# A change to a kernel

A Trainium2 kernel in raw Bass. Each change is traced through the code before it is run; then its result is given, and at the end why.

## The inputs

From the reference program:

~~~python
D_MODEL = 1024
BATCH = 1
SEQ = 512
DEPTH = 2
N_MIXERS = 2
PLE_DIM = 256
CONV_DIM = D_MODEL
CONV_WIDTH = 31
HEAD_DIM = 64
HEADS_PER_GROUP = 8
DILATION_GROUPS = ((128, 1), (512, 4), (2048, 16))
N_GROUPS = len(DILATION_GROUPS)
QKV_DIM = N_GROUPS * HEADS_PER_GROUP * HEAD_DIM
ATTN_OUT_DIM = HEADS_PER_GROUP * HEAD_DIM
BLOCK = 128
ROPE_THETA = 500000.0
ROT_DIM = HEAD_DIM // 4
EPS = 1e-6
NEG_INF = -1e30
N_CONV_LAYERS = (DEPTH + 1) // 2
N_ATTN_LAYERS = DEPTH // 2
OUT_SCALE = (2.0 * DEPTH) ** -0.5
PLE_SCALE = 0.5
DEPTH_2 = 1
CHUNK = 64
ATT_HEADS = 8
ATT_KV_HEADS = 2
ATT_HEAD_DIM = 64
IDX_HEADS = 8
IDX_HEAD_DIM = 64
TOPK_MAX = 256
Q_BLOCK = 128
MLSTM_HEADS = 4
MLSTM_QK_DIM = 64
MLSTM_V_DIM = 128
CONV_WIDTH_2 = 4
MIX_A = ATT_HEADS * ATT_HEAD_DIM
MIX_B = MLSTM_HEADS * MLSTM_V_DIM
D_FF = 2816
D_IN = sum(SPLIT_WIDTHS)
_drawn_inputs = setup_inputs
def setup_inputs(seed=0):
    out = dict(first_inputs(seed))
    for name, value in second_inputs(seed + 1).items():
        if name != "x":
            out[name + "_2"] = value
    return out
def setup_inputs(seed=0):
    import zlib
    import numpy as np
    out = dict(_drawn_inputs(seed))
    spreads = {}
    factors = {'norm_g': 7.191,
     'conv_dw_b': 5.406,
     'conv_ln_g': 8.0,
     'conv_ln_b': 8.0,
     'attn_q_norm': 8.0,
     'attn_k_norm': 8.0,
     'ple_norm_g': 33.731,
     'ffn1_norm_2': 5.276,
     'mix_norm_2': 3.849,
     'q_norm_2': 94.389,
     'k_norm_2': 92.637,
     'idx_k_norm_2': 112.232,
     'conv_b_2': 28.871,
     'b_i_2': 200.0,
     'b_f_2': 39.472,
     'm_head_norm_2': 64.0,
     'ffn2_norm_2': 23.702}
    for name, (base, spread) in spreads.items():
        noise = np.random.default_rng([zlib.crc32(name.encode()), seed]).standard_normal(out[name].shape)
        drawn = base * np.exp(spread * noise) if base else spread * noise
        out[name] = __import__('jax').numpy.asarray(drawn.astype(out[name].dtype))
    for name, factor in factors.items():
        out[name] = (out[name] * factor).astype(out[name].dtype)
    return out
~~~

## The kernel

This version passes the check below. Parts that the changes do not touch are left out, as marked.

~~~python
from collections import defaultdict
from contextlib import ExitStack, contextmanager
import numpy as np
import concourse.bass as bass
from concourse import mybir
P = 128
S = 512
# ... lines 8 to 14 stand in the diff
CONV_W = 31
D_FF = 2816
FF = D_FF // P
HEAD = 64
GROUPS = 3
# ... lines 20 to 30 left out
for _name, _n in (("norm_g0", 8), ("norm_g1", 8), ("ple_g0", 8), ("ple_g1", 8), ("taps", 8 * 32), ("ln_g", 8),
# ... lines 32 to 37 left out
CONSTS = {"ident": 0, "ones": 128, "head_ones": 256, "diag_block": 384, "diag_causal": 512}
NCONST = 640
N_TILES = 32 + 4 + 8 + 8 + 40 + 4 + 8 + (2 * FF + 24) + 40 + 8 + 8 + (2 * FF + 24)
READS = (8, 8, 8, 8, 40, 4, 8, FF, 8, 28, 16, 4, 8, FF, 8)
TILES = (32, 4, 8, 8, 40, 4, 8, 2 * FF, 24, 28, 16, 4, 8, 2 * FF, 24)
# ... lines 43 to 49 stand in the diff
DIAG = (1,) * KC
PE_TAPS = [tuple(range(2, 2 * 8 + 1, 2)) if n == 1 else tuple(range(2, 31, 2)) + (29,) for n in DIAG]
DVE_TAPS = [tuple(t for t in range(CONV_W) if t not in taps) for taps in PE_TAPS]
CONV0 = [sum(3 + n for n in DIAG[:c]) for c in range(KC + 1)]
PAD = 32
class Counts:
    def __init__(self):
        self.n, self.rate, self.i = defaultdict(int), {}, None
    def at(self, sem, off=0):
        v = self.n.get(sem, 0) + off
        if self.i is not None and self.rate.get(sem, 0):
            if v <= 0 and not isinstance(sem, str):
                raise ValueError(f"a wait in a loop against {v}: {sem.name}")
            return self.i * self.rate[sem] + v
        return v
    def up(self, sem, by=1):
        self.n[sem] = self.n.get(sem, 0) + by
        return self.at(sem)
    @contextmanager
    def repeat(self, eng, times, rates):
        before = dict(self.n)
# ... lines 71 to 75 left out
        made = {s: v - before.get(s, 0) for s, v in self.n.items() if v != before.get(s, 0)}
        if made != {s: r for s, r in rates.items() if r}:
            raise ValueError("rates: " + str({(s if isinstance(s, str) else s.name): r for s, r in made.items()}))
        for s, r in made.items():
# ... lines 80 to 82 left out
SUM_SLOT = {t + 1: n for n, t in enumerate(QK_TILES)}
# ... lines 84 to 94 left out
FILL_NO = {u: n for n, u in enumerate(FILL)}
SIGMOIDS_AT = 9
RAW_TILES = 3
SPARSE_UNITS = [(c, half, b) for b in range(NQ) for c in range(4) for half in range(2)]
TIMES = {"chunk": 4 * len(QK_TILES), "unit": 4 * UNITS}
def build(nc, weights, x_in, ple_in, pos_in, params_in, consts_in, masks_in, out, spill):
    ctx = ExitStack()
    with ctx:
# ... lines 103 to 110 left out
        H_hi, H_lo = scope(("H_hi", [P, KC, S], F32R), ("H_lo", [P, KC, S], F32R))
# ... lines 112 to 115 left out
        w_raw = sb("w_raw", [P, RING, D])
        w_hi = sb("w_hi", [P, RING, D], F32R)
        w_lo = sb("w_lo", [P, RING, D], F32R)
# ... lines 119 to 126 left out
        ps = ctx.enter_context(nc.psum_tensor("ps", [P, 8, S], F32))
# ... lines 128 to 134 left out
        with ExitStack() as s_first:
            ex, at_C, at_S = [s_first.enter_context(nc.sbuf_tensor(n, [P, S], F32)) for n in ("ex", "at_C", "at_S")]
            G_hi, G_lo, pl_P1 = scope(("G_hi", [P, KC, S], F32R), ("G_lo", [P, KC, S], F32R),
# ... lines 138 to 147 left out
            (at_raw, at_pair, at_mask, at_T, at_SG, at_Sm, at_PT, at_st, at_Yh, at_Yl, at_V) = scope(
# ... lines 149 to 151 left out
                ("at_Yh", [P, 4, S], F32R), ("at_Yl", [P, 4, S], F32R), ("at_V", [P, 6, S], F32))
            at_vT = tmp[:, 1, :]
        mid_hi, mid_lo = scope(("mid_hi", [P, FF, S], F32R), ("mid_lo", [P, FF, S], F32R))
        m_hi, m_lo = scope(("m_hi", [P, KC, S], F32R), ("m_lo", [P, KC, S], F32R))
        with ExitStack() as s_mix:
            def keep(n, sh, dt):
                return s_mix.enter_context(nc.sbuf_tensor(n, sh, dt))
            N_hi, N_lo = keep("N_hi", [P, KC, S], F32R), keep("N_lo", [P, KC, S], F32R)
# ... lines 160 to 163 left out
            with ExitStack() as s_ml:
                ml_U, ml_k, ml_m, ml_h, ml_EB, ml_cT = [s_ml.enter_context(nc.sbuf_tensor(n, sh, F32)) for n, sh in (
# ... lines 166 to 172 left out
        landed = [sem(f"landed{i}") for i in range(RING)]
# ... lines 174 to 179 left out
        lo_done = sem("lo_done")
        tile_done = sem("tile_done")
        read_out = sem("read_out")
# ... lines 183 to 202 left out
        split_hi = sem("split_hi")
        split_lo = sem("split_lo")
# ... lines 205 to 246 left out
                if v and s not in (tile_done, read_out, "prep", "tile") and s not in landed:
# ... lines 248 to 293 left out
        def bank_of(tile):
            return tile % 4
# ... lines 296 to 300 left out
        def _(sp):
# ... lines 302 to 307 left out
            with sp.Fori(1, n_tiles // RING) as i:
                for u in range(RING):
                    sp.wait_ge(lo_done, RING * i + u - RING + 1)
                    sp.dma_start(w_raw[:, u, :], weights[RING * i + u]).then_inc(landed[u], 16)
            for n in range(n_tiles // RING * RING, n_tiles + AHEAD):
                sp.wait_ge(lo_done, n - RING + 1)
                sp.dma_start(w_raw[:, n % RING, :], weights[n % N_TILES]).then_inc(landed[n % RING], 16)
            for m in range(KC):
                sp.wait_ge(read_out, READ0[LAST] + m + 1)
# ... lines 317 to 324 left out
        def _(act):
# ... lines 326 to 332 left out
            def prep():
                n = k.n.get("prep", 0)
                s = n % RING
                act.wait_ge(landed[s], k.up(landed[s], 16))
                if n >= RING:
                    act.wait_ge(tile_done, k.at("prep", 1 - RING))
                copy(w_hi[:, s, :], w_raw[:, s, :]).then_inc(hi_done, 1)
                k.up("prep")
            def prep_rates(tiles, **more):
                return {"prep": tiles, **{landed[s]: 4 * tiles for s in range(RING)}}
# ... lines 343 to 350 left out
            def guess(bank, scale, made=None, times=1):
                made = x_totalled if made is None else made
                act.wait_ge(made, k.up(made, times))
# ... lines 354 to 356 left out
                act.activation(r0[:, :], r0[:, :], ACT.Exp, scale=-0.5).then_inc(r0_done, 1)
                k.up(r0_done)
            def guess_var():
                act.wait_ge(var_done, k.up(var_done))
                link(act.activation(r0[:, :], var[:, :], ACT.Ln))
                act.activation(r0[:, :], r0[:, :], ACT.Exp, scale=-0.5).then_inc(r0_done, 1)
# ... lines 363 to 371 left out
            def new_x(m, n, hi, gain, made):
                act.wait_ge(made, k.up(made))
                if hi is not None:
                    for j in range(m, m + n):
                        act.activation(hi[:, j, :], X[:, j, :], ACT.Copy, scale=col(gain, j)).then_inc(split_hi, 1)
                        k.up(split_hi)
                square_x(m, n)
            def split(dst, src_slot=None, src=None):
                act.wait_ge(tmp_done, k.up(tmp_done))
                copy(dst, tmp[:, src_slot, :] if src is None else src).then_inc(split_hi, 1)
                k.up(split_hi)
            def norm():
                logs()
                guess(4, 1.0 / D)
                for c in range(KC):
                    split(H_hi[:, c, :], c % 2)
            def ple(hi, gain):
                prep()
                logs()
                guess(4, 1.0 / D)
                for u in range(KC):
                    k.up(tile_done)
                    act.wait_ge(read_out, k.up(read_out))
                    act.activation(sq[:, u % 2, :], tmp[:, u % 2, :], ACT.Sigmoid).then_inc(gated, 1)
                    k.up(gated)
                    if u < KC - 1:
                        prep()
                    new_x(u, 1, hi, gain, x_new)
            def adds_to_x(parts, hi, gain, squared=True, between=None, keep=False):
                for u in range(KC):
                    if between is not None:
                        between(u)
                    for _ in range(parts):
                        prep()
                    if squared:
                        new_x(u, 1, hi, gain, read_out)
                    if keep:
                        act.dma_start(spill[:, u:u + 1, :], X[:, u:u + 1, :]).then_inc(x_kept, 16)
            def ffn_up():
                logs()
                guess(4, 1.0 / D)
                with k.repeat(act, FF // 2, {scaled: 2, tmp_done: 2, gated: 2, split_hi: 2, **prep_rates(4)}) as i:
                    for j in range(2):
# ... lines 415 to 420 left out
                        copy(chunk(mid_hi, 2 * i + j), tmp[:, j:j + 1, :]).then_inc(split_hi, 1)
# ... lines 422 to 439 left out
            for c in range(KC):
                split(H_hi[:, c, :], c % 2)
# ... lines 442 to 447 left out
            for c in range(KC):
                act.wait_ge(tile_done, k.up(tile_done, 2))
# ... lines 450 to 458 left out
                act.wait_ge(tile_done, k.up(tile_done))
# ... lines 460 to 463 left out
                k.up(tile_done, DIAG[c])
# ... lines 465 to 468 left out
            def projected(t):
                act.wait_ge(tile_done, k.up(tile_done))
# ... lines 471 to 490 left out
            for c in range(KC + 1):
# ... lines 492 to 496 left out
                if c:
                    split(H_hi[:, c - 1, :], src=cv_Y[:, c - 1, :])
# ... lines 499 to 507 left out
            begin(k, 2)
            def angles(u):
                if u == 6:
                    act.wait_ge(angles_done, 2)
# ... lines 512 to 517 stand in the diff
            ple(H_hi, "norm_g1")
            stage_end(act, "act", k, 3)
            begin(k, 4)
            act.wait_ge(spilled, 32)
            act.dma_start(at_mask[:, :, :], masks_in).then_inc(mask_loaded, 16)
            k.up(dve_out)
            normed = k.n[n_done]
            for c in range(5):
                a = c - 1
                for j in range(SLOTS):
# ... lines 528 to 546 left out
                    if v is not None:
# ... lines 548 to 553 left out
                    if j == 0 and a >= 1:
                        split(at_Yh[:, a - 1, :], 0)
                    if c < 4:
                        k.up(tile_done)
# ... lines 558 to 563 left out
                        elif j % 3 == 2:
                            pass
                        else:
                            act.wait_ge(tile_done, k.at(tile_done))
# ... lines 568 to 580 left out
            split(at_Yh[:, 3, :], 0)
# ... lines 582 to 585 left out
            for m in range(4):
                prep()
                new_x(2 * m, 2, G_hi, "ple_g1", read_out)
            stage_end(act, "act", k, 5)
            begin(k, 6)
            ple(H_hi, "ffn1")
# ... lines 592 to 597 left out
            adds_to_x(3, H_hi, "mix", keep=True)
# ... lines 599 to 604 left out
            for c in range(KC):
                split(N_hi[:, c, :], c % 2)
# ... lines 607 to 609 left out
            k.up(tile_done, RAW_TILES)
            k.up(read_out, RAW_TILES)
# ... lines 612 to 617 left out
            for t in range(13):
                if t == 2:
                    act.wait_ge(small_turned, 1)
                    act.activation(IW[:, :, :], ps[:, 4, :].rearrange("p (b r) -> p b r", r=P)[:, :, 0:8],
                                   ACT.Copy, scale=(HEAD ** -0.5) * (8 ** -0.5)).then_inc(small_copied, 1)
# ... lines 623 to 625 left out
                    link(act.activation(ml_m[:, 0, :], ml_m[:, 0, :], ACT.Exp, scale=-1.0))
# ... lines 627 to 646 left out
                if t >= RAW_TILES:
# ... lines 648 to 651 left out
                    act.wait_ge(tile_done, k.up(tile_done))
                    copy(first_out(t), ps[:, bank_of(TILES0[9] + t), :]).then_inc(read_out, 1)
# ... lines 654 to 667 left out
            for s_ in range(15):
# ... lines 669 to 698 left out
                if s_ < len(MIX_TILES):
                    prep()
                    act.wait_ge(tile_done, k.up(tile_done))
# ... lines 702 to 719 left out
            for u in range(32):
# ... lines 721 to 725 left out
                if u - 1 in FILL and FILL[u - 1][0] != "pb":
                    kind, n = FILL[u - 1]
                    act.wait_ge(tile_done, k.at(tile_done))
# ... lines 729 to 743 left out
                if u in FILL:
                    prep()
                    k.up(tile_done)
# ... lines 747 to 756 left out
            for m in range(4):
                prep()
                act.wait_ge(tmp_done, k.up(tmp_done))
                copy(m_hi[:, 2 * m:2 * m + 2, :], mb[:, 2 * m:2 * m + 2, :]).then_inc(split_hi, 1)
# ... lines 761 to 765 left out
            adds_to_x(1, H_hi, "ffn2")
# ... lines 767 to 771 left out
            adds_to_x(3, None, None, squared=False)
            stage_end(act, "act", k, 14)
        @block.vector
        def _(dve):
# ... lines 776 to 780 left out
            def prep():
                n = k.n.get("prep", 0)
                s = n % RING
                dve.wait_ge(hi_done, k.up(hi_done))
                dve.tensor_tensor(w_lo[:, s, :], w_raw[:, s, :], w_hi[:, s, :].bitcast(F32), ALU.subtract)\
                    .then_inc(lo_done, 1)
                k.up("prep")
            def prep_rates(tiles):
                return {"prep": tiles, hi_done: tiles}
            def newton(bank, scale, to, made=None, times=1, read=None):
                k.up(x_totalled if made is None else made, times)
                dve.wait_ge(r0_done, k.up(r0_done))
                moved = dve.tensor_scalar(var[:, :], ps[:, bank, :], scale, EPS, ALU.mult, ALU.add)
                if read is None:
                    link(moved)
                else:
                    moved.then_inc(read, 1)
# ... lines 798 to 804 left out
            def head_var(bank):
                dve.wait_ge(sq_used, k.up(sq_used))
                dve.scalar_tensor_tensor(var[:, :], ps[:, bank, :], 1.0 / HEAD, ex[:, :], ALU.mult, ALU.add)\
# ... lines 808 to 821 left out
            def split_x(m, n, hi, lo, gain):
                if hi is not None:
                    for j in range(m, m + n):
                        dve.wait_ge(split_hi, k.up(split_hi))
                        dve.scalar_tensor_tensor(lo[:, j, :], X[:, j, :], col(gain, j), hi[:, j, :].bitcast(F32),
                                                 ALU.mult, ALU.subtract).then_inc(split_lo, 1)
                        k.up(split_lo)
                sum_x(n)
            def add_x(m, n, src, scale, made):
                dve.scalar_tensor_tensor(X[:, m:m + n, :], src, scale, X[:, m:m + n, :], ALU.mult, ALU.add)\
                    .then_inc(made, 1)
                dve.wait_ge(made, k.up(made))
            def split(dst, src, hi):
                dve.wait_ge(split_hi, k.up(split_hi))
                dve.tensor_tensor(dst, src, hi.bitcast(F32), ALU.subtract).then_inc(split_lo, 1)
                k.up(split_lo)
            def normed(gain, hi=H_hi, lo=H_lo, between=()):
                for c in range(KC + 1):
                    if c < KC:
                        if c >= 2:
                            dve.wait_ge(split_lo, k.at(split_lo))
                        dve.scalar_tensor_tensor(tmp[:, c % 2, :], X[:, c, :], col(gain, c), rx[:, :], ALU.mult,
                                                 ALU.mult).then_inc(tmp_done, 1)
                        k.up(tmp_done)
                    if c:
                        split(lo[:, c - 1, :], tmp[:, (c - 1) % 2, :], hi[:, c - 1, :])
                    if c in between:
                        between[c]()
            def ple(pl_P, hi, lo, gain):
                prep()
                newton(4, 1.0 / D, rx)
                link(dve.memset(var[:, :], 0.0))
                for u in range(KC):
                    if u:
                        prep()
                    v = u % 2
                    dve.wait_ge(tile_done, k.up(tile_done))
                    dve.tensor_tensor(tmp[:, v, :], ps[:, bank_of(k.n["prep"] - AHEAD - 1), :], rx[:, :], ALU.mult)\
                        .then_inc(read_out, 1)
                    k.up(read_out)
                    if u:
                        split_x(u - 1, 1, hi, lo, gain)
                    dve.wait_ge(gated, k.up(gated))
# ... lines 865 to 871 stand in the diff
                    for _ in range(parts):
                        prep()
                    if u and squared:
                        split_x(u - 1, 1, hi, lo, gain)
                    if between is not None:
# ... lines 877 to 882 stand in the diff
            def ffn_up():
                newton(4, 1.0 / D, rx)
                with k.repeat(dve, FF // 2, {scaled: 2, read_out: 2, tmp_done: 2, gated: 2, split_hi: 2, split_lo: 2,
                                             tile_done: 4, **prep_rates(4)}) as i:
                    for j in range(2):
                        prep()
                        dve.wait_ge(tile_done, k.up(tile_done))
                        dve.tensor_tensor(sq[:, j, :], ps[:, bank_of(k.n["prep"] - AHEAD - 1), :], rx[:, :],
# ... lines 891 to 893 left out
                        dve.wait_ge(tile_done, k.up(tile_done))
                        dve.tensor_tensor(tmp[:, j, :], ps[:, bank_of(k.n["prep"] - AHEAD - 1), :], rx[:, :],
# ... lines 896 to 900 left out
                        split(chunk(mid_lo, 2 * i + j), tmp[:, j:j + 1, :], chunk(mid_hi, 2 * i + j))
# ... lines 902 to 918 left out
            for c in range(KC):
# ... lines 920 to 923 left out
                for n, t in enumerate(DVE_TAPS[c]):
# ... lines 925 to 928 left out
                    elif n == 1:
# ... lines 930 to 941 left out
                    elif n in (5, 9, 13) or n == 14 and DIAG[c] == 2:
# ... lines 943 to 945 left out
                dve.wait_ge(tile_done, TILES0[0] + CONV0[c + 1])
# ... lines 947 to 958 left out
            for c in range(KC + 2):
# ... lines 960 to 968 left out
                if c >= 2:
                    split(H_lo[:, c - 2, :], cv_Y[:, c - 2, :], H_hi[:, c - 2, :])
# ... lines 971 to 975 left out
            def angles(u):
                ang, n, part = rp[:, 1, :], rp[:, 2, :], rp[:, 3, :]
                if u == 1:
                    dve.wait_ge(pos_loaded, 16)
                    link(dve.tensor_copy(part, rp[:, 0, :].bitcast(I32)))
                    link(dve.tensor_scalar(ang, part, col("inv_freq"), None, ALU.mult))
# ... lines 982 to 985 left out
                    link(dve.tensor_scalar(n, n, ROUND, None, ALU.subtract))
                    link(dve.scalar_tensor_tensor(dst, n, -TURN[0], ang, ALU.mult, ALU.add))
                if u in (3, 5):
                    dst, shift = ((at_C[:, :], 0.0), (rp[:, 4, :], float(np.pi / 2)))[u == 5]
                    link(dve.tensor_scalar(dst, dst, shift, None, ALU.add))
# ... lines 991 to 997 stand in the diff
            stage_end(dve, "dve", k, 3)
            begin(k, 4)
            dve.wait_ge(spilled, 32)
            dve.wait_ge(angles_used, 2)
# ... lines 1002 to 1010 left out
            def gate(a):
# ... lines 1012 to 1018 left out
                split(at_Yl[:, a, :], tmp[:, 0, :], at_Yh[:, a, :])
            silus = k.n[gated]
            k.up(gated, 4)
            for c in range(5):
                a = c - 1
                for j in range(SLOTS):
                    if c < 4 and j - 1 in SUM_SLOT:
                        head_var(1)
                    if a >= 0 and 0 <= j - 1 < UNITS:
# ... lines 1028 to 1032 left out
                        bank, probs = unit_home(a, u)
                        link(dve.tensor_tensor_reduce(
                            out=probs, in0=flat(ps[:, bank:bank + 2, :])[:, 0:768], in1=at_mask[:, u % 4, :],
                            scale=HEAD ** -0.5, scalar=TAKEN, op0=ALU.add, op1=ALU.max, accum_out=st[:, 0:1]))
                        dve.tensor_scalar(st[:, 1:2], st[:, 0:1], -1.0, None, ALU.mult).then_inc(m_done, 1)
                    if c < 4:
# ... lines 1039 to 1042 left out
                        k.up(tile_done)
                        k.up(read_out)
                        if j == 9 or j % 3 == 2:
                            dve.wait_ge(tile_done, k.at(tile_done))
                        if j == 9:
                            dve.tensor_tensor(at_SG[:, c % 2, :], ps[:, 0, :], rx[:, :], ALU.mult).then_inc(read_out, 1)
                        elif j % 3 == 2:
# ... lines 1050 to 1072 left out
            for m in range(4):
                dve.wait_ge(tile_done, k.up(tile_done))
# ... lines 1075 to 1077 left out
                if m:
                    split_x(2 * m - 2, 2, G_hi, G_lo, "ple_g1")
            split_x(6, 2, G_hi, G_lo, "ple_g1")
# ... lines 1081 to 1083 left out
            ple(pl_P1, H_hi, H_lo, "ffn1")
# ... lines 1085 to 1089 left out
            adds_to_x(3, 0.5, H_hi, H_lo, "mix")
            stage_end(dve, "dve", k, 8)
            begin(k, 9)
            def first_raw(t):
                dve.wait_ge(tile_done, TILES0[9] + t + 1)
                dve.tensor_tensor(first_out(t), ps[:, bank_of(TILES0[9] + t), :], rx[:, :], ALU.mult)\
# ... lines 1096 to 1100 left out
            normed("mix", N_hi, N_lo, {4: prep, KC: prep})
# ... lines 1102 to 1126 left out
            def masked(u):
# ... lines 1128 to 1133 left out
                link(dve.tensor_tensor_reduce(out=ds_P[:, u % 2, 0:n], in0=ps[:, 4 + u % 2, 0:n], in1=bias,
                                              scale=HEAD ** -0.5, scalar=TAKEN, op0=ALU.add, op1=ALU.max,
# ... lines 1136 to 1191 left out
            for s_ in range(15):
# ... lines 1193 to 1220 left out
                if s_ - 1 in HEAD_SUMS:
                    kind, m = HEAD_SUMS[s_ - 1]
                    newton(7, 1.0 / (P if kind == "h" else HEAD), rs, sq_used, read=sum_read)
                    if kind == "c":
                        src, gain = dsa_chunk(m)
                        dve.scalar_tensor_tensor(src, src, col(gain), rs[:, :], ALU.mult, ALU.mult)\
# ... lines 1227 to 1240 left out
            def gate(u):
                m = FILL[u][1]
                dve.wait_ge(tile_done, TILES0[10] + FILL_NO[u] + 1)
# ... lines 1244 to 1249 left out
            def out_lo(c):
                dve.wait_ge(split_hi, k.up(split_hi))
                q = slice(c * P, (c + 1) * P)
                dve.tensor_tensor(ya_lo[:, :, q], ps[:, 2 + c % 2, :].rearrange("p (c q) -> p c q", q=P),
                                  ya_hi[:, :, q].bitcast(F32), ALU.subtract).then_inc(split_lo, 1)
                k.up(split_lo)
# ... lines 1256 to 1277 left out
            for m in range(4):
                prep()
                dve.wait_ge(gated, k.up(gated))
                dve.wait_ge(tile_done, k.up(tile_done))
# ... lines 1282 to 1286 left out
                split(m_lo[:, 2 * m:2 * m + 2, :], y, m_hi[:, 2 * m:2 * m + 2, :])
                dve.wait_ge(split_lo, k.at(split_lo))
# ... lines 1289 to 1291 left out
            adds_to_x(1, 1.0, H_hi, H_lo, "ffn2")
# ... lines 1293 to 1297 left out
            adds_to_x(3, 0.5, None, None, None, squared=False)
            stage_end(dve, "dve", k, 14)
        @block.tensor
        def _(pe):
            k = Counts()
            k.up(x_summed)
            def tile(groups, arriving=None, room=None):
                s = k.n.get("tile", 0) % RING
                k.up("tile")
                pe.wait_ge(lo_done, k.up(lo_done))
                for bank, first, last, blocks in groups:
                    if room is not None and bank in room:
                        pe.wait_ge(read_out, room[bank])
                    for n, (b, x_hi, x_lo) in enumerate(blocks):
                        if arriving is not None:
                            pe.wait_ge(split_lo, arriving[n])
                        wh = w_hi[:, s, b * P:(b + 1) * P]
                        wl = w_lo[:, s, b * P:(b + 1) * P]
                        for q, (w, x) in enumerate(((wh, x_hi), (wh, x_lo), (wl, x_hi))):
# ... lines 1317 to 1322 stand in the diff
                return [(first + b, hi[:, at + b, :], lo[:, at + b, :]) for b in range(n)]
            def single(hi, lo, arriving=None, least=0):
                pe.wait_ge(read_out, max(least, k.at(read_out, -3)))
                tile([(bank_of(k.n["tile"]), True, True, blocks(hi, lo))], arriving)
                k.up(read_out)
            def pair(hi, lo, arriving=None):
                pe.wait_ge(read_out, k.at(read_out, -1))
                for n in range(2):
                    tile([(bank_of(k.n["tile"]), True, True, blocks(hi, lo))], None if n else arriving)
                k.up(read_out)
            def sum_squares(c, n, bank=4, lhsT=None):
                pe.wait_ge(sq_done, k.up(sq_done))
                pe.matmul(ps[:, bank, :], ones if lhsT is None else lhsT, sq[:, (k.n[sq_done] - 1) % 2, :],
                          start=c == 0, stop=c == n - 1).then_inc(sq_used, 1)
                k.up(sq_used)
            def norm(bank=4):
                pe.wait_ge(x_summed, k.at(x_summed))
                pe.matmul(ps[:, bank, :], ones, var[:, :], start=True, stop=True).then_inc(x_totalled, 1)
                k.up(x_totalled)
                k.up(r0_done)
                k.up(rs_done)
# ... lines 1344 to 1354 stand in the diff
                for m in range(KC):
                    pe.wait_ge(read_out, max(first if m // 2 % 2 == last_pair // 2 else first - 1, k.at(read_out, -3)))
                    for part in range(3):
                        n = min(KC, FF - KC * part)
                        tile([(m % 4, part == 0, part == 2, blocks(mid_hi, mid_lo, n=n, at=KC * part))])
                    k.up(read_out)
            def up():
                for u in range(2):
                    pe.wait_ge(read_out, k.at(read_out, -1))
                    tile([(bank_of(k.n["tile"]), True, True, blocks(H_hi, H_lo))], None if u else arrivals())
                    if u == 0:
                        norm()
                    tile([(bank_of(k.n["tile"]), True, True, blocks(H_hi, H_lo))])
                    k.up(read_out)
                with k.repeat(pe, FF // 2 - 1, {"tile": 4, lo_done: 4, read_out: 2}):
                    for u in range(2):
                        pair(H_hi, H_lo)
                k.up(split_lo, FF)
            begin(k, 0)
            pe.wait_ge(con_loaded, 16)
            for q in range(4):
                pe.wait_ge(sq_done, k.up(sq_done))
                for j in range(2):
                    mm = pe.matmul(ps[:, 7, :], ones, (sq, tmp)[q % 2][:, j, :], start=q + j == 0, stop=q + j == 4)
                mm.then_inc(sq_used, 1)
                k.up(sq_used)
            k.up(r0_done)
            k.up(rs_done)
            k.up(split_lo, KC)
            k.up(act_out)
            for c in range(KC):
# ... lines 1386 to 1393 stand in the diff
                if c:
                    pe.wait_ge(y_done, c)
                    pe.matmul(ps[:, 6, :], ones, cv_Y[:, c - 1, :], start=c == 1, stop=False, skip_group_check=True)
                pe.wait_ge(y_lo, c + 1)
                for d in range(DIAG[c]):
                    taps = PE_TAPS[c][8 * d:8 * d + 8]
                    tile([(5, d == 0, d == DIAG[c] - 1, [(n, cv_yh[:, c % 2, PAD - t:PAD - t + S],
                                                          cv_yl[:, c % 2, PAD - t:PAD - t + S])
                                                         for n, t in enumerate(taps)])])
# ... lines 1403 to 1409 left out
            def project(t, at, room):
                pe.wait_ge(read_out, room)
                tile([(at + m, True, True, blocks(pl_hi, pl_lo, n=2, at=2 * (t // 2), first=2 * m)) for m in range(4)])
                k.up(read_out, 2)
            project(0, 0, READ0[1])
            pe.wait_ge(y_done, k.at(y_done))
            pe.matmul(ps[:, 6, :], ones, cv_Y[:, KC - 1, :], start=False, stop=True,
                      skip_group_check=True).then_inc(pe_out, 1)
# ... lines 1418 to 1423 left out
            k.up(split_lo, KC)
            k.up(act_out, KC)
            project(1, 0, READ0[1] + 2)
            pe.wait_ge(rs_done, k.at(rs_done))
            project(2, 4, READ0[1])
# ... lines 1429 to 1441 stand in the diff
            k.up(r0_done)
            k.up(rs_done)
            normed, gated_out = k.n[n_done], k.n[split_lo]
            def unit_scores(a, j):
                if a < 0 or j >= UNITS:
# ... lines 1447 to 1450 left out
                elif a < 3:
                    pe.wait_ge(m_done, UNITS * a + j)
                elif j == 1:
# ... lines 1454 to 1458 left out
                bank = unit_home(a, j)[0]
                q = 6 * (a % 2)
                pe.matmul(ps[:, bank, :], at_raw[rows, q, r:S:4], at_raw[rows, q + 1, :], start=True, stop=True)
                for g in (1, 2):
                    mm = pe.matmul(ps[:, bank + 1, (g - 1) * P:g * P], at_raw[rows, q + 2 * g, r:S:4],
                                   at_raw[rows, q + 2 * g + 1, r:S:4], start=True, stop=True)
                mm.then_inc(s_done, 1)
            def unit_values(a, j):
                if 0 <= j - 2 < UNITS:
                    u = j - 2
                    rows, r = slice(HEAD * (u // 4), HEAD * (u // 4) + HEAD), u % 4
                    if u == 0:
                        pe.wait_ge(v_copied, GROUPS * (a + 1))
                        if a:
                            pe.wait_ge(split_lo, gated_out + a)
                    pe.wait_ge(pt_done, UNITS * a + u + 1)
                    for b in (4, 5, 0, 1, 2, 3):
                        g, v = (0, b) if b < 4 else (b - 3, r)
                        q0, q1 = (0, P) if b >= 4 else (32 * b, min(32 * b + 64, P))
                        mm = pe.matmul(ps[rows, 6, r * P + q0:r * P + q1],
                                       at_V[:, 3 * (a % 2) + g, v * P + rows.start:v * P + rows.stop],
                                       at_PT[:, b * P + q0:b * P + q1], start=b == 4, stop=b == 3,
                                       skip_group_check=True)
                    mm.then_inc(o_done, 1)
                if 0 <= j - 1 < UNITS:
                    pe.wait_ge(p_done, UNITS * a + j)
                    probs = unit_home(a, j - 1)[1]
                    for b in range(6):
# ... lines 1487 to 1495 stand in the diff
                        tile([(0, True, True, blocks(H_hi, H_lo))], arrivals() if first else None)
                        k.up(read_out)
                        if first:
                            pe.wait_ge(x_summed, k.at(x_summed))
                            pe.matmul(ps[:, 4, :], ones, var[:, :], start=True, stop=True).then_inc(x_totalled, 1)
# ... lines 1501 to 1507 left out
                    if c < 4 and j in V_SLOT:
                        g = V_SLOT[j]
                        pe.wait_ge(var_done, len(QK_TILES) * c + 2 * g + 2)
                        for b in range(NQ):
                            v = at_vT[:, b * P:(b + 1) * P] if g == 0 else at_vT[:, b:S:4]
                            mm = pe.transpose(ps[:, 1, b * P:(b + 1) * P], v, ident)
                        mm.then_inc(v_turned, 1)
# ... lines 1515 to 1518 left out
                        if n > 1:
                            pe.wait_ge(v_copied, n // 2)
                        sum_squares(0, 1, 1, head_ones)
            attention_over(k, unit=(s_done, m_done, p_done, t_done, pt_done, o_done), chunk=(r0_done, rs_done, n_done))
# ... lines 1523 to 1529 stand in the diff
            squared(4)
# ... lines 1531 to 1537 stand in the diff
            stage_end(pe, "pe", k, 7)
            begin(k, 8)
            down(READ0[8], bank_of(TILES0[8] - 2))
            squared()
            k.up(split_lo, KC)
            stage_end(pe, "pe", k, 8)
            begin(k, 9)
            def turn_values(h, bank):
                pe.wait_ge(read_out, k.at(read_out, -1))
                if h:
                    pe.wait_ge(v_copied, V0 + h)
                for b in range(NQ):
                    mm = pe.transpose(ps[:, bank, b * P:(b + 1) * P], ml_U[:, 4 + h, b * P:(b + 1) * P], ident)
                mm.then_inc(v_turned, 1)
# ... lines 1552 to 1559 stand in the diff
                    pe.wait_ge(read_out, k.at(read_out, -2))
                    for b in range(NQ):
                        mm = pe.transpose(ps[:, 4, b * P:(b + 1) * P], ml_sm[:, b * P:(b + 1) * P], ident)
                    mm.then_inc(small_turned, 1)
                if t == 4:
# ... lines 1565 to 1578 left out
                if t == 9:
                    pe.wait_ge(rs_done, k.at(rs_done))
                    pe.wait_ge(gates_done, 1)
                    for b in range(NQ):
                        mm = pe.transpose(ps[:, 4, 4 * b:4 * b + 4], ml_g[:, 0, b * P:(b + 1) * P], ident[0:4, 0:4])
                    mm.then_inc(small_turned, 1)
# ... lines 1585 to 1609 left out
            for s_ in range(15):
# ... lines 1611 to 1615 left out
                if s_ < len(MIX_TILES):
                    pe.wait_ge(read_out, k.at(read_out, -1))
                    tile([((s_ + 1) % 2, True, True, blocks(N_hi, N_lo))])
# ... lines 1619 to 1621 left out
                if phase == 0 and h < MH:
# ... lines 1623 to 1627 left out
                    for n in range(2):
                        mm = pe.matmul(ps[:, 5 - n, :],
                                       con[0:4, h:h + 1].to_broadcast([4, P]),
                                       ml_m[:, n, :], start=True, stop=True)
                    mm.then_inc(max_made, 1)
                if phase == 1 and h < MH:
                    pe.wait_ge(max_copied, h + 1)
                    pe.wait_ge(qk_copied, MH)
                    for b in range(NQ):
                        mm = pe.matmul(flat(ps[:, 4:7, :])[:, key_block(b)], ml_k[:, h, b * P:(b + 1) * P],
                                       ml_U[0:HEAD, h, b * P:S], start=True, stop=True)
                    mm.then_inc(kq_made, 1)
                if phase == 2 and h < MH:
                    if h:
                        pe.wait_ge(h_done, h)
                    for b in range(NQ):
                        pe.wait_ge(kq_done, NQ * h + b + 1)
                        for bank, w in ((2, ml_U[:, 4 + h, b * P:(b + 1) * P]), (3, ones)):
                            mm = pe.matmul(ps[:, bank, P * b:S], w, ml_E[:, key_block(b)], start=b == 0,
                                           stop=b == NQ - 1, skip_group_check=True)
                    mm.then_inc(sums_made, 1)
                if s_ == 9:
                    pe.wait_ge(sum_read, k.at(sum_read))
                    pe.wait_ge(read_out, k.at(read_out, -1))
                    for b in range(NQ):
                        mm = pe.transpose(ps[:, 7, b * P:(b + 1) * P], ds_kvi[:, 2, b * P:(b + 1) * P], ident)
                    mm.then_inc(v_turned, 1)
# ... lines 1655 to 1665 left out
            k.up(split_lo, MH)
# ... lines 1667 to 1669 left out
            def fill(u):
                kind, n = FILL[u]
                if kind == "pb":
                    pe.wait_ge(read_out, k.at(read_out))
                    pe.wait_ge(split_lo, values)
                    tile([(i, True, True, blocks(yb_hi, yb_lo, n=4, first=4 * i)) for i in range(2)])
                else:
                    pe.wait_ge(read_out, k.at(read_out, -1))
                    tile([(FILL_NO[u] % 2, True, True, blocks(N_hi, N_lo))])
                k.up(read_out)
            values = k.n[split_lo]
            pe.wait_ge(sum_read, k.at(sum_read))
            for u in range(33):
                if u < 32:
                    b = SPARSE_UNITS[u][2]
                    pe.wait_ge(p_done, k.up(p_done))
                    for kb in range(b + 1):
                        mm = pe.transpose(ps[:, 6 + u % 2, kb * P:(kb + 1) * P],
                                          ds_P[:, u % 2, kb * P:(kb + 1) * P], ident)
                    mm.then_inc(t_done, 1)
# ... lines 1690 to 1694 left out
                if u:
# ... lines 1696 to 1698 left out
                    if u % 8 == 1 and b >= 2:
                        pe.wait_ge(split_lo, values + b - 1)
                    for kb in range(b + 1):
                        mm = pe.matmul(ps[rows, 2 + b % 2, c * P:(c + 1) * P],
                                       ds_kvi[:, 2, kb * P + rows.start:kb * P + rows.stop],
                                       ds_PT[:, (u - 1) % 2, kb * P:(kb + 1) * P], start=kb == 0, stop=kb == b)
                    mm.then_inc(o_done, 1)
                    k.up(o_done)
            k.up(m_done, 2)
            k.up(split_lo, 4)
            stage_end(pe, "pe", k, 10)
            begin(k, 11)
            for m in range(4):
                pe.wait_ge(read_out, k.at(read_out, -1))
                if m == 0:
                    pe.wait_ge(split_lo, k.at(split_lo))
                tile([(4 * (m % 2) + 2 + n, True, True, blocks(ya_hi, ya_lo, n=4, first=4 * n)) for n in range(2)])
                k.up(read_out)
# ... lines 1717 to 1724 stand in the diff
            begin(k, 13)
            up()
            stage_end(pe, "pe", k, 13)
            begin(k, 14)
            down(READ0[14], bank_of(TILES0[14] - 2))
# ... lines 1730 to 1755 left out
def _arrays(x, p, positions, norm_g, conv_w_in, conv_dw, conv_dw_b, conv_ln_g, conv_ln_b, conv_w_out, attn_w_in,
# ... lines 1757 to 1762 left out
    at = [0]
# ... lines 1764 to 1782 left out
    for c in range(KC):
        put(np.stack([t[s + c] for s in (0, KC, 2 * KC)]))
        for d in range(DIAG[c]):
            diag = np.zeros((1, P, 8, P), f)
            for n, tap in enumerate(PE_TAPS[c][8 * d:8 * d + 8]):
# ... lines 1788 to 1804 left out
    parts = {"v": _tiles(mv), "o": _tiles(mo), "q": _tiles(q[:, heads]),
             "kv": np.concatenate([_tiles(kk), _tiles(kk), _tiles(v)]), "ga": _tiles(ga), "gb": _tiles(gb),
             "pb": wide(w_proj_b_2[0])}
    for part in (small, mx, np.concatenate([ik, ik], axis=1), iq, mv[:, 0:3 * P]):
        put(_tiles(part))
    for kind, n in MIX_TILES:
        put(parts[kind][n:n + 1])
    for kind, n in FILL.values():
        put(parts[kind][n:n + 1])
# ... lines 1814 to 1822 left out
    param("ple_g0", _cols(ple_norm_g[0]))
# ... lines 1824 to 1870 left out
~~~

## The check

Each version is built for the chip and then run in the instruction-level simulator with its race detector on. The run must end, and the outputs must be finite and agree with the reference within bounds. A version can fail by a data race, a semaphore race, a deadlock, NaN or inf, wrong values, a read of memory that it has not written, or a refusal by the build. The simulator fills memory that was never written with NaN and refuses most reads of bytes that still belong to an earlier tile. The race detector takes semaphore waits and drains, with what follows from them, as order. Queue order serves between TensorE's matmuls and transposes, except in the row-tile case below; on another engine it does not order a compute instruction's write after an earlier compute instruction's read, whatever the distance. It also counts as data races, when nothing orders them, two engines on one PSUM bank and 32-partition quadrant, reads included; two matmuls from different row tiles of one tiling mode into one bank and quadrant; and two Pool instructions in which different Q7 cores both read or both write the same 16 partitions, the cores being counted from each operand's start partition. A wait on an engine's compute instruction covers its earlier compute instructions. Most reads of SBUF or PSUM bytes last written under another tensor's name are refused, padding included.

## Change 1, to the kernel above

~~~diff
--- before.py
+++ after.py
@@ -8,7 +8,7 @@
 D = 1024
 KC = D // P
 RING = 4
-AHEAD = 2
+AHEAD = 3
 EPS = 1e-6
 NEG = -1e30
 TAKEN = -3e38
@@ -43,7 +43,7 @@
 TILES0 = [sum(TILES[:n]) for n in range(15)]
 READ0 = [4 + sum(READS[:n]) for n in range(15)]
 LAST = 14
-BARRIERS = (4,)
+BARRIERS = ()
 PI = 3.1415925
 ROUND = 1.5 * 2.0 ** 23
 TURN = (6.28125, 0.0019350051879882812, 3.019916e-07)
@@ -512,6 +512,7 @@
                     act.activation(at_S[:, :], at_C[:, :], ACT.Sin).then_inc(angles_used, 1)
                     act.wait_ge(angles_used, 1)
                     act.activation(at_C[:, :], rp[:, 4, :], ACT.Sin).then_inc(angles_used, 1)
+            prep()
             adds_to_x(1, G_hi, "ple_g0", between=angles)
             stage_end(act, "act", k, 2)
             begin(k, 3)
@@ -865,7 +866,7 @@
                     link(dve.tensor_tensor(tmp[:, v, :], sq[:, v, :], pl_P[:, u, :], ALU.mult))
                     add_x(u, 1, tmp[:, v:v + 1, :], 1.0, x_new)
                 split_x(KC - 1, 1, hi, lo, gain)
-            def adds_to_x(parts, scale, hi, lo, gain, squared=True, between=None):
+            def adds_to_x(parts, scale, hi, lo, gain, squared=True, between=None, moved=()):
                 if squared:
                     link(dve.memset(var[:, :], 0.0))
                 for u in range(KC):
@@ -877,6 +878,8 @@
                         between(u)
                     dve.wait_ge(tile_done, k.up(tile_done, parts))
                     bank = bank_of(k.n["prep"] - AHEAD - 1) if parts == 1 else u % 4
+                    if u < len(moved):
+                        bank += moved[u]
                     add_x(u, 1, ps[:, bank:bank + 1, :], scale, read_out)
                 if squared:
                     split_x(KC - 1, 1, hi, lo, gain)
@@ -991,7 +994,8 @@
                     for turn_part in TURN[1:]:
                         link(dve.scalar_tensor_tensor(dst, n, -turn_part, dst, ALU.mult, ALU.add))
                     dve.tensor_scalar(dst, dst, PI, -PI, ALU.min, ALU.max).then_inc(angles_done, 1)
-            adds_to_x(1, 1.0, G_hi, G_lo, "ple_g0", between=angles)
+            prep()
+            adds_to_x(1, 1.0, G_hi, G_lo, "ple_g0", between=angles, moved=(4, 4))
             stage_end(dve, "dve", k, 2)
             begin(k, 3)
             ple(pl_P0, H_hi, H_lo, "norm_g1")
@@ -1317,6 +1321,28 @@
                             mm = pe.matmul(ps[:, bank, :], w, x, start=first and n == 0 and q == 0,
                                            stop=last and n == len(blocks) - 1 and q == 2)
                 mm.then_inc(tile_done, 1)
+            def two_tiles(banks, hi, lo, arriving, order, first_done=None):
+                slots = [(k.n["tile"] + n) % RING for n in range(2)]
+                k.up("tile", 2)
+                ready = [k.up(lo_done), k.up(lo_done)]
+                for which, b in order:
+                    if b == 0:
+                        pe.wait_ge(lo_done, ready[which])
+                    pe.wait_ge(split_lo, arriving[b])
+                    wh = w_hi[:, slots[which], b * P:(b + 1) * P]
+                    wl = w_lo[:, slots[which], b * P:(b + 1) * P]
+                    for q, (w, x) in enumerate(((wh, hi), (wh, lo), (wl, hi))):
+                        mm = pe.matmul(ps[:, banks[which], :], w, x[:, b, :], start=b == 0 and q == 0,
+                                       stop=b == KC - 1 and q == 2, skip_group_check=True)
+                    if b == KC - 1:
+                        mm.then_inc(tile_done, 1)
+                        if which == 0 and first_done is not None:
+                            first_done()
+            def by_turns():
+                return [(which, b) for b in range(KC) for which in range(2)]
+            def held_back(late, filling):
+                first, second = [(0, b) for b in range(KC)], [(1, b) for b in range(KC)]
+                return first[:KC - late] + second[:filling] + first[KC - late:] + second[filling:]
             def arrivals(per=1):
                 return [k.n[split_lo] - KC // per + 1 + n // per for n in range(KC)]
             def blocks(hi, lo, n=KC, at=0, first=0):
@@ -1344,11 +1370,12 @@
             def squared(n=KC):
                 k.up(x_squared, n)
                 k.up(x_summed, n)
-            def ple(hi, lo, least=(0,) * KC):
-                for u in range(KC):
-                    single(hi, lo, None if u else arrivals(), least[u])
-                    if u == 0:
-                        norm()
+            def ple(hi, lo, late, filling, least=(0,) * KC):
+                pe.wait_ge(read_out, max(least[1], k.at(read_out, -2)))
+                two_tiles([bank_of(k.n["tile"] + n) for n in range(2)], hi, lo, arrivals(), held_back(late, filling), norm)
+                k.up(read_out, 2)
+                for u in range(2, KC):
+                    single(hi, lo, None, least[u])
                 squared()
                 k.up(split_lo, KC)
             def down(first, last_pair):
@@ -1386,8 +1413,11 @@
                 if c >= 2:
                     pe.wait_ge(read_out, k.at(read_out, -1))
                 a = 2 * (c % 2)
-                tile([(a, True, True, blocks(H_hi, H_lo))], None if c else arrivals())
-                tile([(a + 1, True, True, blocks(H_hi, H_lo))])
+                if c == 0:
+                    two_tiles((a, a + 1), H_hi, H_lo, arrivals(), by_turns())
+                else:
+                    tile([(a, True, True, blocks(H_hi, H_lo))])
+                    tile([(a + 1, True, True, blocks(H_hi, H_lo))])
                 if c:
                     pe.wait_ge(gate_out, c)
                 tile([(4, True, True, blocks(H_hi, H_lo))])
@@ -1429,13 +1459,16 @@
             project(3, 0, READ0[1] + 4)
             stage_end(pe, "pe", k, 1)
             begin(k, 2)
-            for u in range(KC):
-                single(H_hi, H_lo, None if u else arrivals(), READ0[2] if u < 4 else 0)
+            pe.wait_ge(read_out, READ0[1] + 6)
+            two_tiles((4, 5), H_hi, H_lo, arrivals(), by_turns())
+            k.up(read_out, 2)
+            for u in range(2, KC):
+                single(H_hi, H_lo, None, READ0[2] if u < 6 else 0)
             squared()
             k.up(split_lo, KC)
             stage_end(pe, "pe", k, 2)
             begin(k, 3)
-            ple(G_hi, G_lo)
+            ple(G_hi, G_lo, 1, 3)
             stage_end(pe, "pe", k, 3)
             begin(k, 4)
             k.up(dve_out)
@@ -1487,9 +1520,20 @@
                         mm = pe.transpose(ps[:, 4 + b // 4, (b % 4) * P:(b % 4 + 1) * P],
                                           probs[:, b * P:(b + 1) * P], ident)
                     mm.then_inc(t_done, 1)
+            def first_projection(n, pairs):
+                s = k.n["tile"] % RING
+                for b in pairs:
+                    wh, wl = (w[:, s, (4 * n + b) * P:(4 * n + b + 1) * P] for w in (w_hi, w_lo))
+                    for q, (w, x) in enumerate(((wh, at_Yh), (wh, at_Yl), (wl, at_Yh))):
+                        mm = pe.matmul(ps[:, n, :], w, x[:, b, :], start=b == 0 and q == 0, stop=b == 3 and q == 2,
+                                       skip_group_check=True)
+                return mm
             for c in range(5):
                 a = c - 1
                 for j in range(SLOTS):
+                    if c == 4 and j == 9:
+                        pe.wait_ge(lo_done, k.n[lo_done] + 1)
+                        first_projection(0, range(3))
                     if c < 4:
                         first = c == 0 and j == 0
                         pe.wait_ge(read_out, k.at(read_out, -1 if first else 0))
@@ -1523,7 +1567,14 @@
             k.up(split_lo, 4)
             stage_end(pe, "pe", k, 4)
             begin(k, 5)
-            for m in range(4):
+            first_projection(1, range(3))
+            pe.wait_ge(split_lo, k.at(split_lo))
+            first_projection(0, (3,))
+            first_projection(1, (3,)).then_inc(tile_done, 1)
+            k.up("tile")
+            k.up(lo_done)
+            k.up(read_out)
+            for m in range(1, 4):
                 pe.wait_ge(read_out, k.at(read_out, -1))
                 tile([(2 * (m % 2) + n, True, True, blocks(at_Yh, at_Yl, n=4, first=4 * n)) for n in range(2)])
                 k.up(read_out)
@@ -1531,7 +1582,7 @@
             k.up(split_lo, KC)
             stage_end(pe, "pe", k, 5)
             begin(k, 6)
-            ple(G_hi, G_lo, [READ0[6] - 1] * 2 + [READ0[6]] * 2 + [0] * 4)
+            ple(G_hi, G_lo, 2, 4, [READ0[6] - 1] * 2 + [READ0[6]] * 2 + [0] * 4)
             stage_end(pe, "pe", k, 6)
             begin(k, 7)
             up()
@@ -1552,8 +1603,14 @@
             for t in range(13):
                 if t == RAW_TILES:
                     k.up(split_lo, KC)
-                single(*((H_hi, H_lo) if t < RAW_TILES else (N_hi, N_lo)), arrivals() if t in (0, RAW_TILES) else None,
-                       READ0[9] - 3 + bank_of(k.n["tile"]) if t < 4 else 0)
+                if t < RAW_TILES:
+                    single(H_hi, H_lo, None if t else arrivals(), READ0[9] - 3 + bank_of(k.n["tile"]))
+                elif t == RAW_TILES:
+                    pe.wait_ge(read_out, max(READ0[9] - 3 + bank_of(k.n["tile"]), k.at(read_out, -2)))
+                    two_tiles([bank_of(k.n["tile"] + n) for n in range(2)], N_hi, N_lo, arrivals(), by_turns())
+                    k.up(read_out, 2)
+                elif t > RAW_TILES + 1:
+                    single(N_hi, N_lo)
                 if t == 0:
                     norm()
                 if t == 2:
@@ -1717,8 +1774,11 @@
             k.up(split_lo, 4)
             stage_end(pe, "pe", k, 11)
             begin(k, 12)
-            for u in range(KC):
-                single(m_hi, m_lo, None if u else arrivals(2), READ0[12] - 1 if u < 4 else 0)
+            pe.wait_ge(read_out, max(READ0[12] - 1, k.at(read_out, -2)))
+            two_tiles([bank_of(k.n["tile"] + n) for n in range(2)], m_hi, m_lo, arrivals(2), held_back(2, 4))
+            k.up(read_out, 2)
+            for u in range(2, KC):
+                single(m_hi, m_lo, None, READ0[12] - 1 if u < 4 else 0)
             squared()
             k.up(split_lo, KC)
             stage_end(pe, "pe", k, 12)
~~~

### Trace

1. The diff, in order.
- `AHEAD` 2→3: SP's tail loads, DVE's `bank_of(k.n["prep"] - AHEAD - 1)`.
- `BARRIERS` (4,)→().
- ACT and DVE: one extra `prep()` at the head of stage 2; DVE `adds_to_x` gains `moved=(4, 4)`.
- PE: new `two_tiles`, `by_turns`, `held_back`, interleaving two weight tiles over two banks.
- `ple` (stages 3, 6), stage 0 at `c == 0`, stage 2 (banks 4, 5), stage 9 at t = 3, 4, and stage 12 use them, with changed `read_out` waits.
- `first_projection`: part of stage 5's tile 0 moves into stage 4 at c = 4, j = 9 (bank 0).

2. Tile numbers. Prefix sums of `TILES` give TILES0[2]=36, [3]=44, [5]=92, [6]=96, [9]=172, [12]=220, total 296. READ0[1]=12, READ0[2]=20, READ0[3]=28.

3. Does the lead agree with the banks? The initial preps are left out. If stage 2 was entered with lead 2, the extra prep makes `prep` 39; at u=0 another makes 40, and 40-3-1=36, bank 0, plus 4 gives bank 4. At u=1: 37, bank 1+4=5. At u=2: 38, bank 2, and `single` writes tile 38 into bank 2. At u=7: tile 43, bank 3. All match PE. The added prep fits an initial lead of two, and the printed lines do not contradict it.

4. Ring with lead 3. ACT's prep n waits `tile_done` >= n-3, so tile n-4, last user of slot n%4, is finished. During tile t the prep is t+3 and waits for tile t-1. Stage 2: extra prep n=38 waits 35 (projection 2), n=39 waits 36 (projection 3), n=40 waits 37 (tile 36). None depends on later ACT work. In `down`, the last of three preps for u waits for tile T+3u+1; that tile needs only earlier `read_out` values. In `ffn_up`, a pair's preps wait for the previous pair's second tile and for this pair's first, neither needing the current read. SP's tail ends at n=298, waiting `lo_done` >= 295; preps total 299. No cycle appears.

5. Stage 0, `two_tiles((0, 1), ...)`. Slots are 0 and 1, `ready` is 1 and 2, and each block b waits for `arriving[b]`. Two `tile_done` increments replace two; ACT still waits `k.up(tile_done, 2)`. Start is on b=0, q=0 of each bank. The PSUM page says `first_mm` clears only the bank holding the output, so two open groups in different banks do not disturb each other.

6. Stage 2 banks 4 and 5. Their last writer was `project(2, 4, READ0[1])`. PE waits `READ0[1] + 6` = 18. Could 18 be met by a read of projection 3 while one of projection 2 is pending? The reads are left out; the code's `READ0[1] + 4` before projection 3 treats them as two per projection in order, and on that footing 18 covers banks 4–7. Tiles u=2..5 wait at least 20, clearing banks 0–3. u=6 (bank 2) waits 20+6-3=23, meaning u=0,1,2 read. Stage 3 then waits 26, covering u=4 and u=5, the readers of banks 0 and 1; bank 4's read at 21 precedes `norm`.

7. Stage 3, `held_back(1, 3)`: first 0–6, second 0–2, first 7, then `norm` through `first_done`, then second 3–7. `norm` waits `x_summed`, made by DVE after the last split, which needs no stage 3 result. Tile 45's weights were prepared in stage 2. Stage 6 with (2, 4): `least[1]` is READ0[6]-1, which is m=2 read, the last user of banks 0 and 1. Closed.

8. The early projection. Who wrote `at_Yh`/`at_Yl` 0–2? At c=4, j=2, `unit_values` with a=3, u=0 waits `split_lo` >= gated_out+3; each DVE split follows its `split_hi` wait. That precedes j=9 on PE. Weights: `k.n[lo_done] + 1` is tile 92, prepared three ahead by stage 4's preps, slot 0, matching `k.n["tile"] % RING`.

9. Is bank 0 free at j=9? `unit_home` is left out, and the last chunk could use banks 0 and 1 for scores. At j=8 PE waits `p_done` >= 24+8=32, after the last unit's scores were read by DVE. DVE's projection reads of chunk 3 lie earlier on that engine, so a wait on work that follows them covers them. Bank 1 is covered the same way.

10. Stage 5's rest. `first_projection(1, range(3))` starts bank 1; then `split_lo` is waited for all four and block 3 finishes both banks; only the last matmul increments `tile_done`. Starts occur at b=0 alone, stops at b=3. The bookkeeping raises tile, `lo_done` and `read_out` once each, as `tile` plus the old loop did. m=1 uses banks 2, 3; m=2 waits READ0[5]+1, the read of banks 0, 1.

11. What did the barrier order? `stage_end` and lines 582–585 and 1081–1083 are left out. Stage 5's ACT writes to `G_hi` wait `read_out`, made by DVE after a `tile_done` from a PE matmul later than all stage 4 matmuls. DVE's `G_lo` follows `split_hi`. Suppose an ACT-issued DMA refilled attention bytes at once: ACT's `split(at_Yh[:, 3, :], 0)` waits `tmp_done` from gate 3, which follows the last attention values; what remains is reads and writes of `at_Y`, which stage 5 also read after the old barrier. No printed access loses its order.

12. Stage 9. Raw tiles 172–174 use banks 0–2. At t=3 the banks are 3 and 0. The wait is max(READ0[9], READ0[9]+3-2): one raw read done, so bank 0 is free, and bank 3 was freed by stage 8. Tile 176 is prepared before `normed`, by a prep whose ACT side waits only for raw tile 172. At t=4 nothing is issued twice, since `elif t > RAW_TILES + 1` starts at t=5; t=5 (bank 1) waits +2. The t=2 transposes remain before the pair, so ACT's `small_turned` wait is served.

13. Stage 12. `arrivals(2)` gives four values, two blocks each. Banks 0 and 1 were not used in stage 11 (2, 3, 6, 7); the wait READ0[12]-1 covers m=2, last on banks 2 and 3, so u=2 and u=3 hold too. Slots 0 and 1 carry tiles 220 and 221, prepared in stage 11.

14. Weighing. No fault follows from the printed lines. The riskiest new access is the early write of bank 0 at j=9, closed by `pe.wait_ge(p_done, UNITS * a + j)` at j=8 and the `split_lo` wait at j=2. Remaining doubt lies in the unseen initial preps, the stage 1 reads behind READ0[1]+6, and the removed barrier's hidden users. The forecast is a pass.

Verdict before the run: it passes the check (chance of passing: 77 in 100).

### Result

The version failed with a data race.

~~~text
RaceCondition: Single-core race (core 0)
READ(mid_hi) without proper synchronization with prior op WRITE(mid_hi) which is Activation instruction #641, but this READ is only synchronized with Activation instructions through #640.
Prior Instruction I-1398 : ACT Activation out=[dt.float32r@mid_hi_set:R[Activation_tmp_1396][[11264, 128], [1, 512]]] in=[dt.float32@tmp_set+512:[[1024, 128], [1, 512]], 0, 1, 0] func=ActivationFunctionType.Copy  update:S[split_hi]++1
Current Instruction I-9653 :  PE Matmult out=[dt.float32@ps_set:[[4096, 128], [1, 512]]] in=[dt.float32r@mid_hi_set+10752:[[11264, 128], [1, 512]], dt.float32r@w_hi_set+2688:[[4096, 128], [1, 128]]] start_tensor_calc=False stop_tensor_calc=False tile_size=(128, 128) tile_position=(0, 0) 
~~~

## Trying a fix

The PE matmul I-9653 reads `mid_hi` at offset 10752 = 21 * 512, chunk 21. Its writer is ACT instruction #641, which increments `split_hi`; PE is ordered only through ACT #640. `down` has no wait for `mid_hi` or `mid_lo`: the one order is `lo_done` in `tile`. With T the first tile of `down`, part 2 of m = 0 is tile T+2 and reads chunks 16 to 21. At `AHEAD = 2` its prep came in `adds_to_x`, after every copy of `ffn_up`. At `AHEAD = 3` the last four preps of `ffn_up` are T-1 to T+2, likely two per `j`, so T+2 is prepared before chunk 21 is copied. A repair must make PE wait for all `FF` splits. A `split_lo` wait covers both halves, and before part 2 it leaves parts 0 and 1 free. Stages 8 and 14 share `down`.

~~~diff
--- before.py
+++ after.py
@@ -1384,4 +1384,6 @@
                     for part in range(3):
                         n = min(KC, FF - KC * part)
+                        if m == 0 and part == 2:
+                            pe.wait_ge(split_lo, k.at(split_lo))
                         tile([(m % 4, part == 0, part == 2, blocks(mid_hi, mid_lo, n=n, at=KC * part))])
                     k.up(read_out)
~~~

PE's `up` ends with `k.up(split_lo, FF)`, so `k.at(split_lo)` names the split of chunk 21, which follows its `split_hi` wait. Chunks 0 to 15 are split before T and T+1 are prepared. The last split needs only tiles of `up`, so the wait closes no cycle, and no count moves. The main risk is a later fault hidden so far: stages 9 to 14 have not been reached, and left-out lines there may also have leaned on the shorter lead. Chance of passing: 79 in 100.

The patched version passed the check.

The simulator finds no race with the patch, so the guessed risk of a hidden fault did not show; a chip is untested. The patch cures the fault, though blocks 0 to 4 of part 2 also wait for chunk 21. "the one order is `lo_done`" is too narrow: `down` also has `pe.wait_ge(read_out, ...)`, which does not cover chunk 21. "stages 9 to 14 have not been reached" was an inference, since the message names no stage. "Likely two per `j`" rests partly on left-out lines.

## Why change 1 failed

A read on PE needs a wait that follows the write of those bytes; a weight semaphore covers activations only as far as its increment follows their writes. Before the change, the `lo_done` for tile 150 came after DVE's last `split(chunk(mid_lo, ...))`, which itself waits for `split_hi`. The Trainium skill's architecture overview says that engines synchronize only through semaphores, so a chip could read a stale chunk too (not run).

The trace in hindsight. Step 4 looked at `down` only for cycles. Its "that tile needs only earlier `read_out` values" is false as a full list of needs: it leaves out the bytes of `blocks(mid_hi, mid_lo, n=n, at=KC * part)`. The tile it names, T+3u+1, is a part 1, while the race is in part 2 of m = 0; no step asked which wait orders those bytes.

The printed code showed it. `down` calls `tile` without `arriving`, and `up` has a bare `k.up(split_lo, FF)`. The second `tensor_tensor` of each `ffn_up` pass takes its bank from `k.n["prep"] - AHEAD - 1`, so its prep is already counted there, and the split comes after it. With a lead of 3, the preps at the end of stage 7 number 148 + 3 = 151, so tile 150's is inside the loop. With a lead of 2 they number 150, and tile 150's falls in stage 8.

The same gap stood in stage 14, through the same `down`, and the wait in the patched version closes both. Step 14's "No fault follows from the printed lines" is therefore false; it looked at bank 0 and the barrier instead. The trace named no other fault.

To carry over. When a change lengthens the weight-prefetch lead, check each matmul whose activations have no wait of their own: the weight semaphore may have been ordering them only because that prefetch used to come after the last activation write.
